# Tile loads and stores moved from the sync queue to an unrolled GpSimd program, with running DMA counts and a relay semaphore to the vector engine

A Trainium2 kernel in Tile, reviewed for correctness before it was run.

## The reference

~~~python
import numpy as np
def setup_inputs():
    batch = 256
    channels = 256
    length = 4096
    return {
        "x": np.random.randn(batch, channels, length).astype(np.float32),
        "eps": np.float32(1e-5),
    }
def reference(x: np.ndarray, eps: np.float32) -> np.ndarray:
    mean = np.mean(x, axis=2, keepdims=True)
    var = np.var(x, axis=2, keepdims=True)
    return ((x - mean) / np.sqrt(var + eps)).astype(np.float32)
import numpy as _np_drawn
_drawn = setup_inputs
def setup_inputs():
    _np_drawn.random.seed(60284312)
    return _drawn()
~~~

## The kernel before

This version passed the check below.

~~~python
from contextlib import ExitStack
import concourse.bass as bass
import concourse.tile as tile
from concourse import bass_utils, mybir
from concourse._compat import with_exitstack
@with_exitstack
def kernel_body(
    ctx: ExitStack,
    tc: tile.TileContext,
    x: bass.AP,
    eps: bass.AP,
    out: bass.AP,
):
    nc = tc.nc
    fp32 = mybir.dt.float32
    AX = mybir.AxisListType
    AF = mybir.ActivationFunctionType
    ALU = mybir.AluOpType
    P = 128
    K = 4
    BUFS = 3
    Q = 3072
    x_flat = x.flatten_outer_dims()
    out_flat = out.flatten_outer_dims()
    n, d = x_flat.shape
    assert n % (P * K) == 0 and d & (d - 1) == 0
    ntiles = n // (P * K)
    x_t = x_flat.rearrange("(t p k) d -> t p k d", p=P, k=K)
    out_t = out_flat.rearrange("(t p k) d -> t p k d", p=P, k=K)
    assert ntiles == 128
    half = K // 2
    pool = ctx.enter_context(tc.tile_pool(name="pool", bufs=1))
    psum = ctx.enter_context(tc.tile_pool(name="psum", bufs=1, space=bass.MemoryType.PSUM))
    eps_tile = pool.tile([P, 1], fp32)
    junk = psum.tile([P, d], fp32)
    X = [pool.tile([P, K, d], fp32, name=f"x{s}") for s in range(BUFS)]
    mean, ss, std, rstd, nbias = (
        [pool.tile([P, K], fp32, name=f"{name}{s}") for s in range(BUFS)]
        for name in ("mean", "ss", "std", "rstd", "nbias")
    )
    loaded = [nc.alloc_semaphore(f"loaded{s}") for s in range(BUFS + 1)]
    stored = [nc.alloc_semaphore(f"stored{s}") for s in range(BUFS + 1)]
    own_v = nc.alloc_semaphore("own_v")
    own_a = nc.alloc_semaphore("own_a")
    means = nc.alloc_semaphore("means")
    stds = nc.alloc_semaphore("stds")
    scaled = nc.alloc_semaphore("scaled")
    done = [nc.alloc_semaphore(f"done{s}") for s in range(BUFS + 1)]
    ready = nc.alloc_semaphore("ready")
    def take(engine, sem, count):
        engine.wait_ge(sem, count)
        engine.sem_clear(sem)
    V, A, S = nc.vector, nc.scalar, nc.sync
    def vector_tile(s, r0=0, k=K, ld=None, dn=None):
        x = X[s]
        ld = loaded[s] if ld is None else ld
        dn = done[s] if dn is None else dn
        own = 0
        def mine(instruction):
            nonlocal own
            own += 1
            return instruction.then_inc(own_v, 1)
        if ld:
            take(V, ld, 16)
        for r in range(r0, r0 + k):
            V.tensor_scalar(
                out=x[:, r, :], in0=x[:, r, :], scalar1=1.0 / d, scalar2=None, op0=ALU.mult, op1=ALU.add,
                accum_out=mean[s][:, r : r + 1],
            ).then_inc(means, 1)
        for b in range(r0, r0 + k, 2):
            c = slice(b, b + 2)
            final = b == r0 + k - 2
            if final:
                take(V, stds, (b - r0) // 2 + 1)
            else:
                V.wait_ge(stds, (b - r0) // 2 + 1)
            mine(V.reciprocal(out=rstd[s][:, c], in_=std[s][:, c]))
            V.wait_ge(own_v, own)
            mine(V.scalar_tensor_tensor(
                out=nbias[s][:, c], in0=mean[s][:, c], scalar=-1.0 / d, in1=rstd[s][:, c], op0=ALU.mult, op1=ALU.mult
            ))
            if final:
                take(V, own_v, own)
            else:
                V.wait_ge(own_v, own)
            if final:
                V.sem_inc(scaled, 1)
            for r in range(b, b + 2):
                c = slice(r, r + 1)
                f = slice(Q, d) if r == r0 + k - 1 else slice(0, d)
                V.tensor_scalar(
                    out=x[:, r, f], in0=x[:, r, f], scalar1=rstd[s][:, c], scalar2=nbias[s][:, c],
                    op0=ALU.mult, op1=ALU.add,
                ).then_inc(dn, 1)
    def scalar_tile(s, r0=0, k=K, ld=None, dn=None):
        x = X[s]
        dn = done[s] if dn is None else dn
        last = r0 + k - 1
        own = 0
        def mine(instruction):
            nonlocal own
            own += 1
            return instruction.then_inc(own_a, 1)
        for r in range(r0, last + 1):
            c = slice(r, r + 1)
            if own:
                A.wait_ge(own_a, own)
            if r == last:
                take(A, means, k)
            else:
                A.wait_ge(means, r - r0 + 1)
            mine(A.activation(
                out=junk, in_=x[:, r, :], func=AF.Square, bias=mean[s][:, c], scale=-float(d), accum_out=ss[s][:, c]
            ))
            if (r - r0) % 2:
                c = slice(r - 1, r + 1)
                if r == last:
                    take(A, own_a, own)
                else:
                    A.wait_ge(own_a, own)
                A.activation(
                    out=std[s][:, c], in_=ss[s][:, c], func=AF.Sqrt, bias=eps_tile, scale=1.0 / d**3
                ).then_inc(stds, 1)
        c = slice(last, last + 1)
        take(A, scaled, 1)
        A.activation(
            out=x[:, last, :Q], in_=x[:, last, :Q], func=AF.Identity, bias=nbias[s][:, c], scale=rstd[s][:, c]
        ).then_inc(dn, 1)
    def rows_of(ap, t):
        if isinstance(t, int):
            return ap[t]
        first, period, count, i = t
        ap = ap[first : first + period * (count - 1) + 1 : period]
        return ap[bass.ds(i, 1)].rearrange("o p k d -> p (o k) d")
    def store(s, t):
        take(S, done[s], K + 1)
        S.dma_start(out=rows_of(out_t, t), in_=X[s][:, :, :]).then_inc(stored[s], 16)
    def load(s, t, wait=True):
        if wait:
            take(S, stored[s], 16)
        S.dma_start(out=X[s][:, :, :], in_=rows_of(x_t, t)).then_inc(loaded[s], 16)
    def half_of(h):
        return slice(h * half, (h + 1) * half)
    def second(sems, s, h):
        return sems[BUFS] if h else sems[s]
    def store_half(s, t, h):
        r = half_of(h)
        take(S, second(done, s, h), half + 1)
        S.dma_start(out=out_t[t][:, r, :], in_=X[s][:, r, :]).then_inc(second(stored, s, h), 16)
    def halves(tile_fn, s, first):
        for h in range(2):
            ld = second(loaded, s, h) if first or h == 0 else False
            tile_fn(s, h * half, half, ld, second(done, s, h))
    last = ntiles - 1
    rounds = (ntiles - 5) // BUFS
    L0 = 2
    with tc.tile_critical():
        with nc.Block() as block:
            @block.sync
            def _(sync):
                for h in range(2):
                    r = half_of(h)
                    S.dma_start(out=X[0][:, r, :], in_=x_t[0][:, r, :]).then_inc(second(loaded, 0, h), 16)
                load(1, 1, wait=False)
                store_half(0, 0, 0)
                store_half(0, 0, 1)
                load(2, 2, wait=False)
                store(1, 1)
                take(S, stored[BUFS], 16)
                load(0, 3)
                with S.Fori(0, rounds) as i:
                    for t in range(L0, L0 + BUFS):
                        store(t % BUFS, (t, BUFS, rounds, i))
                        load((t + 2) % BUFS, (t + 2, BUFS, rounds, i))
                load(last % BUFS, last)
                store((last - 2) % BUFS, last - 2)
                store((last - 1) % BUFS, last - 1)
                store_half(last % BUFS, last, 0)
                store_half(last % BUFS, last, 1)
                for s in ((last - 2) % BUFS, (last - 1) % BUFS, last % BUFS, BUFS):
                    take(S, stored[s], 16)
            @block.vector
            def _(vector):
                V.memset(eps_tile, eps / d**2).then_inc(ready, 1)
                halves(vector_tile, 0, True)
                vector_tile(1)
                with V.Fori(0, rounds) as i:
                    for j in range(BUFS):
                        vector_tile((L0 + j) % BUFS)
                vector_tile((last - 2) % BUFS)
                vector_tile((last - 1) % BUFS)
                halves(vector_tile, last % BUFS, False)
            @block.scalar
            def _(scalar):
                take(A, ready, 1)
                halves(scalar_tile, 0, True)
                scalar_tile(1)
                with A.Fori(0, rounds) as i:
                    for j in range(BUFS):
                        scalar_tile((L0 + j) % BUFS)
                scalar_tile((last - 2) % BUFS)
                scalar_tile((last - 1) % BUFS)
                halves(scalar_tile, last % BUFS, False)
_INS = ['x', 'eps']
_OUTS = [((256, 256, 4096), 'float32')]
_NUMBERS = {'eps': 9.999999747378752e-06}
def kernel(**inputs):
    import numpy as _np
    import concourse.bacc as _bacc
    import concourse.tile as _tile
    from concourse import mybir as _mybir
    from concourse.bass_utils import run_bass_kernel_spmd as _run
    nc = _bacc.Bacc("TRN2", target_bir_lowering=False, num_devices=1)
    arrays, args = {}, []
    for name in _INS:
        if name in _NUMBERS:
            args.append(_NUMBERS[name])
            continue
        a = _np.ascontiguousarray(inputs[name])
        if a.dtype.kind in "iu":
            a = a.astype(_np.int64)
        arrays[f"in_{name}_dram"] = a
        args.append(nc.dram_tensor(f"in_{name}_dram", a.shape, _mybir.dt.from_np(a.dtype), kind="ExternalInput").ap())
    for i, (shape, dtype) in enumerate(_OUTS):
        dt = _mybir.dt.from_np(_np.dtype(dtype))
        args.append(nc.dram_tensor(f"out_{i}_dram", shape, dt, kind="ExternalOutput").ap())
    with _tile.TileContext(nc) as tc:
        kernel_body(tc, *args)
    r = _run(nc, [arrays], core_ids=[0])
    got = tuple(r.results[0][f"out_{i}_dram"] for i in range(len(_OUTS)))
    return got[0]
~~~

## The change

All loads and stores now issue from GpSimd in one fully unrolled program, in place of the sync engine's hardware loop. DMA semaphores are never cleared: `due` records the total each should reach, and `wait` asks for that total. GpSimd itself waits for each load and then raises `landed`, which the vector engine takes before working on the tile. The three-buffer rotation, the split first and last tiles and the arithmetic stay as they were.

~~~diff
--- before.py
+++ after.py
@@ -46,23 +46,23 @@
     stds = nc.alloc_semaphore("stds")
     scaled = nc.alloc_semaphore("scaled")
     done = [nc.alloc_semaphore(f"done{s}") for s in range(BUFS + 1)]
     ready = nc.alloc_semaphore("ready")
+    landed = nc.alloc_semaphore("landed")
     def take(engine, sem, count):
         engine.wait_ge(sem, count)
         engine.sem_clear(sem)
-    V, A, S = nc.vector, nc.scalar, nc.sync
+    V, A, S = nc.vector, nc.scalar, nc.gpsimd
     def vector_tile(s, r0=0, k=K, ld=None, dn=None):
         x = X[s]
-        ld = loaded[s] if ld is None else ld
         dn = done[s] if dn is None else dn
         own = 0
         def mine(instruction):
             nonlocal own
             own += 1
             return instruction.then_inc(own_v, 1)
-        if ld:
-            take(V, ld, 16)
+        if ld is not False:
+            take(V, landed, 1)
         for r in range(r0, r0 + k):
             V.tensor_scalar(
                 out=x[:, r, :], in0=x[:, r, :], scalar1=1.0 / d, scalar2=None, op0=ALU.mult, op1=ALU.add,
                 accum_out=mean[s][:, r : r + 1],
@@ -125,29 +125,30 @@
         take(A, scaled, 1)
         A.activation(
             out=x[:, last, :Q], in_=x[:, last, :Q], func=AF.Identity, bias=nbias[s][:, c], scale=rstd[s][:, c]
         ).then_inc(dn, 1)
-    def rows_of(ap, t):
-        if isinstance(t, int):
-            return ap[t]
-        first, period, count, i = t
-        ap = ap[first : first + period * (count - 1) + 1 : period]
-        return ap[bass.ds(i, 1)].rearrange("o p k d -> p (o k) d")
-    def store(s, t):
-        take(S, done[s], K + 1)
-        S.dma_start(out=rows_of(out_t, t), in_=X[s][:, :, :]).then_inc(stored[s], 16)
-    def load(s, t, wait=True):
-        if wait:
-            take(S, stored[s], 16)
-        S.dma_start(out=X[s][:, :, :], in_=rows_of(x_t, t)).then_inc(loaded[s], 16)
+    due = {}
+    def transfer(out, in_, sem):
+        due[sem.name] = due.get(sem.name, 0) + 16
+        S.dma_start(out=out, in_=in_).then_inc(sem, 16)
+    def wait(sem):
+        S.wait_ge(sem, due[sem.name])
     def half_of(h):
         return slice(h * half, (h + 1) * half)
     def second(sems, s, h):
         return sems[BUFS] if h else sems[s]
-    def store_half(s, t, h):
-        r = half_of(h)
-        take(S, second(done, s, h), half + 1)
-        S.dma_start(out=out_t[t][:, r, :], in_=X[s][:, r, :]).then_inc(second(stored, s, h), 16)
+    def load(t, h=None):
+        s = t % BUFS
+        r = slice(0, K) if h is None else half_of(h)
+        transfer(X[s][:, r, :], x_t[t][:, r, :], second(loaded, s, h))
+    def store(t, h=None):
+        s = t % BUFS
+        r = slice(0, K) if h is None else half_of(h)
+        take(S, second(done, s, h), (K if h is None else half) + 1)
+        transfer(out_t[t][:, r, :], X[s][:, r, :], second(stored, s, h))
+    def tell(t, h=None):
+        wait(second(loaded, t % BUFS, h))
+        S.sem_inc(landed, 1)
     def halves(tile_fn, s, first):
         for h in range(2):
             ld = second(loaded, s, h) if first or h == 0 else False
             tile_fn(s, h * half, half, ld, second(done, s, h))
@@ -155,31 +156,32 @@
     rounds = (ntiles - 5) // BUFS
     L0 = 2
     with tc.tile_critical():
         with nc.Block() as block:
-            @block.sync
-            def _(sync):
-                for h in range(2):
-                    r = half_of(h)
-                    S.dma_start(out=X[0][:, r, :], in_=x_t[0][:, r, :]).then_inc(second(loaded, 0, h), 16)
-                load(1, 1, wait=False)
-                store_half(0, 0, 0)
-                store_half(0, 0, 1)
-                load(2, 2, wait=False)
-                store(1, 1)
-                take(S, stored[BUFS], 16)
-                load(0, 3)
-                with S.Fori(0, rounds) as i:
-                    for t in range(L0, L0 + BUFS):
-                        store(t % BUFS, (t, BUFS, rounds, i))
-                        load((t + 2) % BUFS, (t + 2, BUFS, rounds, i))
-                load(last % BUFS, last)
-                store((last - 2) % BUFS, last - 2)
-                store((last - 1) % BUFS, last - 1)
-                store_half(last % BUFS, last, 0)
-                store_half(last % BUFS, last, 1)
-                for s in ((last - 2) % BUFS, (last - 1) % BUFS, last % BUFS, BUFS):
-                    take(S, stored[s], 16)
+            @block.gpsimd
+            def _(gpsimd):
+                load(0, 0)
+                load(0, 1)
+                load(1)
+                load(2)
+                tell(0, 0)
+                tell(0, 1)
+                store(0, 0)
+                store(0, 1)
+                tell(1)
+                for t in range(1, ntiles - 2):
+                    store(t)
+                    wait(stored[(t - 1) % BUFS])
+                    if t == 1:
+                        wait(stored[BUFS])
+                    load(t + 2)
+                    tell(t + 1)
+                store(last - 1)
+                tell(last)
+                store(last, 0)
+                store(last, 1)
+                for s in range(BUFS + 1):
+                    wait(stored[s])
             @block.vector
             def _(vector):
                 V.memset(eps_tile, eps / d**2).then_inc(ready, 1)
                 halves(vector_tile, 0, True)
~~~

## The check

The check is the build for the chip, then a run in the instruction-level simulator with its race detector on. The run must end, and the outputs must be finite and agree with the reference within bounds. The ways it can end:

A. it passes
B. a data race: two accesses to the same memory (SBUF, PSUM or DRAM) that nothing orders, a PSUM bank conflict among them
C. a semaphore race: a wait that different increments can meet, or an increment or clear that is not ordered with a wait and can change what the wait sees
D. deadlock or hang: instructions wait on each other for ever, whether the build finds the cycle, the simulator stops, or the run times out
E. NaN or inf turns up in an output or on the way
F. wrong values: finite, but they differ from the reference by more than the check allows
G. a read of memory that was never written or still holds another tile's data, or an access out of bounds
H. the build refuses the kernel: no space, an operand or instruction that the hardware rules do not allow, or a check of the builder such as low-precision accumulation
I. the chip stops the program with an error

## The review, before the run

**DMA counts.** `transfer` adds 16 to `due[sem.name]` per DMA, and `wait` asks for everything issued so far on that semaphore. A wait therefore cannot be met while one of its DMAs is still in flight. This fits the Trainium skill's "DMA: Bandwidth & Descriptors", where only the full 16 means the data landed. Slots 0 and 1 reach about 43·16 = 688. Only GpSimd waits on these semaphores, and nothing clears them. Safe.

**Buffer reuse.** `load(t + 2)` writes slot `(t - 1) % 3` after `wait(stored[(t - 1) % BUFS])`. At t = 1 it also waits on `stored[BUFS]`, which covers both halves of tile 0. The last load is tile 127 into slot 1, after the store of tile 124 from slot 1. Safe.

**Stores against compute.** `store` takes K+1 = 5 on `done[s]` (four vector increments and one scalar), or 3 for a half. The next increments on that semaphore need a later load and a later `tell`, so the clear is ordered before them. The half stores use `done[0]`/`done[3]` for tile 0 and `done[1]`/`done[3]` for tile 127. Safe.

**Counts on `landed`.** GpSimd raises it twice for tile 0, once each for tiles 1 to 126, and once for tile 127: 129 in all. The vector engine takes it twice in the first `halves`, once per `vector_tile` (1 + 41·3 + 2 = 126), and once for the last tile, where h = 1 passes `False`. That is also 129. The totals match.

**Clears on `landed`.** `take(V, landed, 1)` is a wait for 1 followed by a clear to zero. It is sound only if no later increment can arrive before that clear.

- For t ≥ 1, `tell(t + 1)` follows `store(t)`, whose `take` of `done` follows the vector work on tile t, and so its clear. Ordered.
- `tell(1)` follows `store(0, 0)` and `store(0, 1)`. Ordered.
- `tell(last)` follows `store(last - 1)`. Ordered.
- `tell(0, 0)` and `tell(0, 1)` stand back to back. Between the two increments GpSimd waits only for `loaded[BUFS]`, a DMA issued before either. Nothing that the vector engine does orders its first clear before the second increment.

With numbers: if both halves have landed before the vector engine clears, `landed` goes 0, 1, 2. The first `take` then clears 2 to 0. The second half's `take` waits for an increment already spent, while GpSimd waits in `store(0, 1)` for `done[3]`, and the run hangs.

In likely timing the second 4 MiB half lands microseconds after the first, so the values would probably come out right. A detector that goes by ordering should still report the second increment against the clear. The old kernel avoided this by giving the halves separate semaphores, `loaded[0]` and `loaded[3]`. Its `means`, `stds`, `scaled` and `done` all close a handshake before the next increment. This pair is the place that deserves the least trust.

**Data ordering.** The path DMA, `loaded`, GpSimd wait, `landed`, vector wait is a complete chain. The scalar engine reads a row only after `means`. Apart from the `landed` clear, no pair of accesses to X is left open.

**Build.** SBUF holds 3·64 KiB = 192 KiB plus small tiles, unchanged, against about 208 KiB usable. GpSimd moves fp32 to fp32 with contiguous runs and touches no PSUM. `rows_of` has no remaining caller. `sem.name` is presumably available on the handle.

**Numerics.** Unchanged: rows scaled by 1/d, the squared difference taken with `scale=-float(d)`, and std carrying a factor 1/d that the scaled rows cancel.

A 0.17, B 0.03, C 0.68, D 0.06, E 0.01, F 0.01, G 0.01, H 0.03, I 0.00

Forecast: C

## The result

The version failed with a semaphore race.

~~~text
SemaphoreRace: Pool (I-93) increments semaphore 118:landed from 0 to 1 but is not ordered after DVE (I-997), which cleared it: on hardware the increment may land before that and be discarded.
~~~

## The repair

A later version passed the same check. Against the failing version:

~~~diff
--- before.py
+++ after.py
@@ -47,7 +47,7 @@
     scaled = nc.alloc_semaphore("scaled")
     done = [nc.alloc_semaphore(f"done{s}") for s in range(BUFS + 1)]
     ready = nc.alloc_semaphore("ready")
-    landed = nc.alloc_semaphore("landed")
+    landed = [nc.alloc_semaphore(f"landed{h}") for h in range(2)]
     def take(engine, sem, count):
         engine.wait_ge(sem, count)
         engine.sem_clear(sem)
@@ -61,7 +61,7 @@
             own += 1
             return instruction.then_inc(own_v, 1)
         if ld is not False:
-            take(V, landed, 1)
+            take(V, landed[0] if ld is None else ld, 1)
         for r in range(r0, r0 + k):
             V.tensor_scalar(
                 out=x[:, r, :], in0=x[:, r, :], scalar1=1.0 / d, scalar2=None, op0=ALU.mult, op1=ALU.add,
@@ -147,10 +147,10 @@
         transfer(out_t[t][:, r, :], X[s][:, r, :], second(stored, s, h))
     def tell(t, h=None):
         wait(second(loaded, t % BUFS, h))
-        S.sem_inc(landed, 1)
+        S.sem_inc(landed[1] if h else landed[0], 1)
     def halves(tile_fn, s, first):
         for h in range(2):
-            ld = second(loaded, s, h) if first or h == 0 else False
+            ld = landed[h] if first or h == 0 else False
             tile_fn(s, h * half, half, ld, second(done, s, h))
     last = ntiles - 1
     rounds = (ntiles - 5) // BUFS
~~~

## Why

**The lines.** `landed` is a single semaphore that the vector engine empties through `take(V, landed, 1)`: a wait for 1, then a clear. The clear sets the value to zero and does not subtract one. That is safe only if the next increment is forced to come after the clear.

In the GpSimd program these two lines are adjacent:

`tell(0, 0)`
`tell(0, 1)`

Each is `wait(second(loaded, t % BUFS, h))` followed by `S.sem_inc(landed, 1)`. The second waits only for `loaded[3]`, a DMA that was issued before either `tell`. Nothing between the two increments depends on the vector engine having passed its first `take`.

**How the message arises.** In the simulated run the first increment raised `landed` to 1 and DVE cleared it. Pool then raised it again, hence "from 0 to 1". The timing was favourable, but no dependency enforced it, and the detector reports the missing order between that clear and the later increment.

The message does not say which lines of the program I-93 and I-997 come from. Elimination gives it. `tell(1)` stands after `store(0, 0)` and `store(0, 1)`. Every `tell(t + 1)` in the loop stands after `store(t)`, and `tell(last)` after `store(last - 1)`. Each of those stores takes a `done` semaphore that the vector engine raises after its clear for that tile. Apart from the increment of `tell(0, 0)`, which no clear precedes, only the increment of `tell(0, 1)` lacks such a predecessor.

**The other order.** If the second increment lands before the clear, `landed` goes 0, 1, 2 and the clear returns it to 0. In code order GpSimd then runs `store(0, 0)`, `store(0, 1)`, `tell(1)`. The first store can complete its wait, because the vector engine got through the first half. `store(0, 1)` waits for `done[3]` to reach 3. The vector engine, due to start that second half, waits at its `take` for `landed`. The next increment is `tell(1)`, behind `store(0, 1)`. Neither can go on. This order is not run.

**The repair.** `landed` becomes a list of two. These lines work together:

- `S.sem_inc(landed[1] if h else landed[0], 1)` sends the second half's signal to its own semaphore.
- `ld = landed[h] if first or h == 0 else False` and `take(V, landed[0] if ld is None else ld, 1)` make the vector engine wait on the matching one.

`landed[1]` now has one increment, from `tell(0, 1)`, and one take, so no earlier clear can erase it. `landed[0]` has 128 increments: the first half of tile 0 and tiles 1 to 127. It has 128 takes: 1 + 126 + 1. Its second increment, `tell(1)`, follows `store(0, 0)`, which needs `done[0]` increments made after the first clear.

This is a cure, since the increment that could be lost no longer shares a semaphore with the clear. No line of the repair is unrelated. Dropping `second(loaded, s, h)` from `halves` loses nothing: in the failing version `vector_tile` only tested `ld is not False` and ignored which semaphore it was.

**Not settled.** The evidence does not show how often the bad order would occur. One fault is printed for the failing run; that nothing else was wrong rests on the repaired version passing.

## On a chip

Yes, it could: if the second increment reaches `landed` before the vector engine's clear, the signal is lost and the vector engine and GpSimd wait on each other for ever. This rests on the tool message ("may land before that and be discarded") and on the code order; nothing shown tells how likely that timing is on hardware.

## The review in hindsight

The review was right in cause and letter. The deciding step was to go through every increment of `landed` and ask which earlier instruction forces it after the previous clear: "Nothing that the vector engine does orders its first clear before the second increment." Matching totals, 129 against 129, did not close the question, because a clear discards whatever has accumulated.

It also separated likely timing from ordering. It expected the values to come out right and the detector to object all the same, and the printed "from 0 to 1" fits a clear that did come first in that run. Its remark that the old kernel gave the halves `loaded[0]` and `loaded[3]` points at the remedy that was used: one semaphore per half. No real flaw stands out.

## What to carry to other kernels

When a wait is followed by a clear, equal totals of increments and takes do not show that no increment is lost. For each increment, find the instruction that places it after the clear before it. When several signals are merged into one relay semaphore, look first at the prologue and the split tiles, where two signals may go out before any handshake comes back. Giving each outstanding signal its own semaphore removed the fault here.
